# A change to a kernel

A Trainium2 kernel in raw Bass. Each change is traced through the code before it is run; then its result is given, and at the end why.

## The inputs

From the reference program:

~~~python
D_MODEL = 1024
BATCH = 1
SEQ = 512
DEPTH = 1
DEC_BATCH = 8
DEC_SEQ = 4
PAST_LEN = 256
PAGE_SIZE = 128
PLE_DIM = 256
D_FF = 2816
GLA_HEADS = 4
GLA_DK = 64
GLA_DV = 128
GLA_RANK = 16
GLA_GATE_TEMP = 16.0
GLA_CHUNK = 64
SB_HEADS = 8
SB_DH = 64
SB_QBLOCK = 128
SB_BIAS_INIT = -8.0
EPS = 1e-6
GLA_QK_W = GLA_HEADS * GLA_DK
GLA_V_W = GLA_HEADS * GLA_DV
SB_W = SB_HEADS * SB_DH
MIX_WIDTH = GLA_V_W + SB_W
IN_SIZES = (GLA_QK_W, GLA_QK_W, GLA_V_W, GLA_V_W, GLA_RANK, SB_W, SB_W, SB_W)
IN_WIDTH = 2 * GLA_QK_W + 2 * GLA_V_W + GLA_RANK + 3 * SB_W
kernel_name = 'hymba_gla_stickbreak_macaron_decoder_step'
_drawn_inputs = setup_inputs
def setup_inputs(seed: int = 0) -> dict:
    key = jax.random.key(seed)
    ks = jax.random.split(key, 40)
    n_pages = PAST_LEN // PAGE_SIZE
    used = DEC_BATCH * n_pages
    n_pool = used + used // 4
    def nrm(k, shape, scale=1.0):
        return jax.random.normal(k, shape, jnp.float32) * scale
    def gain(k, n):
        return 1.0 + nrm(k, (DEPTH, n), 0.05)
    page_table = jax.random.permutation(ks[0], n_pool)[:used].reshape(DEC_BATCH, n_pages).astype(jnp.int32)
    return {
        'x_prompt': nrm(ks[1], (BATCH, SEQ, D_MODEL)),
        'x_sample': nrm(ks[2], (DEC_BATCH, DEC_SEQ, D_MODEL)),
        'cache_sb_k': nrm(ks[3], (DEPTH, n_pool, PAGE_SIZE, SB_HEADS, SB_DH)),
        'cache_sb_v': nrm(ks[4], (DEPTH, n_pool, PAGE_SIZE, SB_HEADS, SB_DH)),
        'state_gla': nrm(ks[5], (DEPTH, DEC_BATCH, GLA_HEADS, GLA_DK, GLA_DV)),
        'page_table': page_table,
        'p_prompt': nrm(ks[6], (DEPTH, BATCH, SEQ, PLE_DIM)),
        'p_sample': nrm(ks[7], (DEPTH, DEC_BATCH, DEC_SEQ, PLE_DIM)),
        'f1_pre': gain(ks[8], D_MODEL),
        'f1_in': nrm(ks[9], (DEPTH, D_MODEL, 2 * D_FF), D_MODEL ** -0.5),
        'f1_out': nrm(ks[10], (DEPTH, D_FF, D_MODEL), D_FF ** -0.5),
        'f1_post': gain(ks[11], D_MODEL),
        'mix_pre': gain(ks[12], D_MODEL),
        'w_in': nrm(ks[13], (DEPTH, D_MODEL, IN_WIDTH), D_MODEL ** -0.5),
        'gate_w': nrm(ks[14], (DEPTH, GLA_RANK, GLA_QK_W), GLA_RANK ** -0.5),
        'gate_b': nrm(ks[15], (DEPTH, GLA_QK_W), 0.1),
        'gla_norm': gain(ks[16], GLA_DV),
        'sb_norm': gain(ks[17], SB_DH),
        'sb_bias': SB_BIAS_INIT + nrm(ks[28], (DEPTH, SB_HEADS), 0.1),
        'w_out': nrm(ks[18], (DEPTH, MIX_WIDTH, D_MODEL), MIX_WIDTH ** -0.5),
        'mix_post': gain(ks[19], D_MODEL),
        'f2_pre': gain(ks[20], D_MODEL),
        'f2_in': nrm(ks[21], (DEPTH, D_MODEL, 2 * D_FF), D_MODEL ** -0.5),
        'f2_out': nrm(ks[22], (DEPTH, D_FF, D_MODEL), D_FF ** -0.5),
        'f2_post': gain(ks[23], D_MODEL),
        'ple_pre': gain(ks[24], D_MODEL),
        'ple_w_gate': nrm(ks[25], (DEPTH, D_MODEL, D_MODEL), D_MODEL ** -0.5),
        'ple_w_up': nrm(ks[26], (DEPTH, PLE_DIM, D_MODEL), PLE_DIM ** -0.5),
        'ple_post': gain(ks[27], D_MODEL),
    }
def setup_inputs(seed=0):
    import zlib
    import numpy as np
    out = dict(_drawn_inputs(seed))
    spreads = {}
    factors = {'gla_norm': 3.476,
     'sb_bias': 8.0,
     'f2_pre': 2.957,
     'f2_post': 4.226,
     'ple_pre': 19.1,
     'ple_post': 3.482}
    for name, (base, spread) in spreads.items():
        noise = np.random.default_rng([zlib.crc32(name.encode()), seed]).standard_normal(out[name].shape)
        drawn = base * np.exp(spread * noise) if base else spread * noise
        out[name] = __import__('jax').numpy.asarray(drawn.astype(out[name].dtype))
    for name, factor in factors.items():
        out[name] = (out[name] * factor).astype(out[name].dtype)
    return out
~~~

## The kernel

This version passes the check below. Parts that the changes do not touch are left out, as marked.

~~~python
from contextlib import ExitStack
import concourse.bass as bass
from concourse import mybir
F32 = mybir.dt.float32
F32R = mybir.dt.float32r
I32 = mybir.dt.int32
U32 = mybir.dt.uint32
ALU = mybir.AluOpType
ACT = mybir.ActivationFunctionType
P = 128
D_MODEL = 1024
SEQ = 512
# ... lines 13 to 26 left out
GROUPS = (8, 8, 6)
G_FIRST = (0, 8, 16)
G_MAX = max(GROUPS)
PLAIN = 4
BLOCK = 4 * P
N_STEP = F_TILES - PLAIN
SLOT = 8 * 256
# ... lines 34 to 44 left out
class Step:
    def __init__(self, c, i=0):
        self.c, self.i = c, i
        self.n = c + 2 * i
    def parity(self, base):
        return (base + self.c) % 2
    def half(self, base):
        return (base + self.c) // 2 + self.i
def steps(eng, first, end, body):
    pairs = (end - first) // 2
    if pairs > 1:
        with eng.Fori(0, pairs) as i:
            body(Step(first, i))
            body(Step(first + 1, i))
    elif pairs:
        body(Step(first))
        body(Step(first + 1))
    if (end - first) % 2:
        body(Step(end - 1))
def plan():
    at, w, t = {}, 0, 0
    parts = []
    for name in ("f1", "f2"):
        for n, g in enumerate(GROUPS):
# ... lines 69 to 81 left out
def build(nc, a, o):
    at = plan()
    widths = []
    for name in ("f1", "f2"):
        for g in GROUPS:
# ... lines 87 to 93 left out
    with ctx:
# ... lines 95 to 101 left out
        raw = sb("raw", [P, 2, SLOT])
        with nc.sbuf_tensor("w_hi", [P, 2, SLOT], F32R) as w_hi, nc.sbuf_tensor("w_lo", [P, 2, SLOT], F32R) as w_lo:
            pass
        hold_w = sb("hold_w", [P, 2, 2, SLOT])
# ... lines 106 to 175 left out
        sb_z = [scratch(extra_flat, 0, [P, 1280]), raw[:, first_slot, 0:1280], scratch(spare[0], 0, [P, 1280]),
                scratch(extra_flat, 2560, [P, 1280]), scratch(dead, 2560, [P, 1280]), raw[:, other_slot, 0:1280],
# ... lines 178 to 225 left out
        att = [scratch(raw[:, slot, :], KD * P, [P, 8, P]) for slot in (first_slot, other_slot)]
# ... lines 227 to 253 left out
        names = """vec_in x_page_in0 x_page_in1 x_page_in2 x_page_in3 x_page_in4 x_page_in5 x_page_in6 x_page_in7 first_hi first_lo small_in first_in0 first_in1 first_in2 table_in page_in0 page_in1 page_in2 page_in3 page_in4 page_in5 page_in6 page_in7 vpage_in8 vpage_in9 vpage_in10 vpage_in11 vpage_in12 vpage_in13 vpage_in14 vpage_in15
            state_in p_in raw_in0 raw_in1 out_done masks_made pool_step
            split_hi split_lo psum_full psum_free0 psum_free1 vec_ready
            a_hi_ready a_lo_ready sq_ready sq_used rstd_ready
            sum_full sum_free upd_ready x_ready g_ready silu_ready h_raw h_hi_ready h_lo_ready
            p_hi_ready p_lo_ready
            z_full z_out z_masked abs_ready e_ready soft_log sp_ready c_full d_ready w_ready o_full o_out
            setup_new zs_full zs_out n_out
            la_full la_sum la_abs la_log la_soft_ready cum_ready
            eb_ready qe_ready kl_diff kl_exp kl_ready klt_full klt_out klb_ready last_ready
# ... lines 264 to 270 stand in the diff
        page_in = [sig[f"page_in{n}"] for n in range(8)]
        vpage_in = [sig[f"x_page_in{n}" if n < KD else f"vpage_in{n}"] for n in range(16)]
        W0 = {n: v[0] for n, v in at.items()}
        T0 = {n: v[1] for n, v in at.items()}
        SQ_BASE = {0: 0, 1: 8, 3: 15, 5: 21, 7: 28}
        SUMMED = {0: 8, 1: 7, 3: 6, 5: 7, 7: 6}
        A_BASE = [0, 8, 24, 32, 48]
        sum_quad = {0: (T0["f1_up0"] + 1) % 2, 1: (T0["f1_down2"] + KD - 1) % 2, 2: T0["in"] % 2,
                    3: T0["f2_up0"] % 2, 4: T0["f2_up0"] % 2, 5: (T0["f2_down2"] + KD - 1) % 2, 6: T0["gate"] % 2,
                    7: T0["end"] % 2}
        EDGES = {0: "in", 1: "f2_up0", 2: "gate"}
# ... lines 282 to 285 left out
        PLACED = {W0["in"] + 2: (w_extra[:, 2560:2688], w_extra[:, 2688:2816]),
                  W0["rest"]: (w_extra[:, 0:KD * P], w_extra[:, KD * P:2 * KD * P]),
                  W0["gate"] + 1: (h_flat[1][:, 0:SLOT], h_flat[1][:, SLOT:2 * SLOT]),
                  W0["gate"] + 2: slot_pair(W0["embed"]), W0["gate"] + 3: slot_pair(W0["gate"])}
        a_flat = [t_[:].rearrange("p k t -> p (k t)") for t_ in (a_hi, a_lo)]
        for name in ("f1_down2", "f2_down2"):
            for n in range(3):
                PLACED[W0[name] + 5 + n] = tuple(t_[:, 1280 * n:1280 * (n + 1)] for t_ in a_flat)
        tail_flat = b_tail[:].rearrange("p a b k t -> p (a b k t)")
        PLACED[W0["out"] + 2] = (h_flat[0][:, 4 * T:4 * T + SLOT], h_flat[1][:, 0:SLOT])
        PLACED[W0["out"] + 3] = (tail_flat[:, 0:SLOT], tail_flat[:, SLOT:2 * SLOT])
        PLACED[W0["f2_up0"] + 2] = tuple(t_[:, 4 * T:4 * T + SLOT] for t_ in h_flat)
        def placed(name, st):
            w = W0[name] + st.c
            return PLACED.get(w, slot_pair(w)) if isinstance(st.i, int) else slot_pair(w)
        def w_cols(name, first, n):
            part = W0[f"{name}_up0"] % 2
            half, c = (part + first // 4) % 2, first % 4 * BLOCK
            return w_hi[:, half, c:c + n * BLOCK], w_lo[:, half, c:c + n * BLOCK]
        def w_sums(name):
            return hold_w[:, :, W0[f"{name}_up0"] % 2, 3 * BLOCK:4 * BLOCK], sq_flat[:, 0:2 * BLOCK]
        def step_no(name, st):
            base = STEP_FIRST[name[:2]] - PLAIN + G_FIRST[int(name[-1])]
            return base + st.n
# ... lines 310 to 316 left out
        def full(eng, t, quad_free=None):
            eng.wait_ge(sig["psum_full"], t + 1)
        def ticket(st, name):
            base = T0[name]
            return base + st.n, st.parity(base), st.half(base)
        def embed_ticket(s_):
            return T0["embed"] + s_ - 1 if s_ else T0["embed_first"]
# ... lines 324 to 328 left out
        def _(sp):
            def load(w, slot, parts, wait=True):
                if wait:
                    sp.wait_ge(sig["split_lo"], w - 1)
                for dst, src in parts:
                    sp.dma_start(dst, src).then_inc(raw_in[slot], 16)
            def up(name, g0):
                def parts(st, slot):
                    src = a[f"{name}_in"][bass.ds(g0 + st.n, 1)].rearrange("a p n -> p (a n)")
                    return [(raw[:, slot, c * 1024:(c + 1) * 1024], src[:, c * 1024:(c + 1) * 1024]) for c in range(2)]
                return parts
            def down(name, g0, g):
                def parts(st, slot):
                    src = a[f"{name}_out"][bass.ds(st.n, 1)].rearrange("a p n -> p (a n)")
                    n = g * P // 2
                    return [(raw[:, slot, c * n:(c + 1) * n], src[:, g0 * P + c * n:g0 * P + (c + 1) * n]) for c in range(2)]
                return parts
            def packed(src, at_):
                def parts(st, slot):
                    v_ = src[bass.ds(at_(st), 1)].rearrange("a p n -> p (a n)")
                    return [(raw[:, slot, c * 1024:(c + 1) * 1024], v_[:, c * 1024:(c + 1) * 1024]) for c in range(2)]
                return parts
            def stage(name, n, parts, first=0):
                w0 = W0[name]
                steps(sp, first, n, lambda st: load(w0 + st.n, st.parity(w0), parts(st, st.parity(w0))))
            def pages():
# ... lines 355 to 360 left out
                full(sp, T0["rest"] + REST - 1)
# ... lines 362 to 366 left out
                def out_weight(n):
                    w = W0["out"] + n
# ... lines 369 to 393 left out
            stage("f1_up0", GROUPS[0], first, first=2)
            for name in ("f1", "f2"):
                for n, (g0, g) in enumerate(zip(G_FIRST, GROUPS)):
# ... lines 397 to 399 left out
                if name == "f1":
                    stage("in", 2, packed(a["w_in"], lambda st: st.n))
                    w = W0["in"] + 2
                    load(w, w % 2, [(raw[:, w % 2, c * 64:(c + 1) * 64], a["w_glr"][:, c * 64:(c + 1) * 64]) for c in range(2)])
                    for n in range(REST):
                        w = W0["rest"] + n
                        load(w, w % 2, [(raw[:, w % 2, c * 512:(c + 1) * 512], a["w_rest"][n][:, c * 512:(c + 1) * 512])
# ... lines 407 to 411 left out
            w = W0["embed"]
            load(w, w % 2, [(raw[:, w % 2, k * D_MODEL:(k + 1) * D_MODEL], a["ple_w_up"][:, k, :]) for k in range(2)])
# ... lines 414 to 426 left out
        def _(pe):
# ... lines 428 to 480 left out
            def edge_last(b, rhs, n_k, tiles, ready=None):
# ... lines 482 to 484 left out
                weights(W0[name] + c)
                open_ticket(t, quad, use)
                for half in range(2):
# ... lines 488 to 495 left out
                    last.then_inc(sig["psum_full" if half else "half_full"], 1)
            def edge_first(b, stage_no, sums=True):
                name = EDGES[b]
                both = [(ticket(Step(c), name), placed(name, Step(c))) for c in range(2)]
                weights(W0[name] + 1)
                for (t, quad, use), pair in both:
                    open_ticket(t, quad, use)
                for half in range(2):
                    for k in range(KD):
                        pe.wait_ge(sig["a_lo_ready"], A_BASE[stage_no] + 8 * half + k + 1)
                        for (t, quad, use), pair in both:
                            last = dense_half(quad, pair, 2, k, KD, (a_hi, a_lo), half)
                            if half and k == KD - 1:
                                last.then_inc(sig["psum_full"], 1)
# ... lines 510 to 513 left out
            def edge_second(b, width=P):
# ... lines 515 to 517 left out
                weights(W0[name] + 2)
# ... lines 519 to 527 left out
                last.then_inc(sig["psum_full"], 1)
            def product(name, n, tiles, n_k, rhs, ready=None, first=0, loop=None, end=None):
                def body(st, ready=None):
                    t, quad, use = ticket(st, name)
                    weights(W0[name] + st.n)
                    open_ticket(t, quad, use)
                    dense(quad, placed(name, st), tiles, n_k, rhs, ready).then_inc(sig["psum_full"], 1)
                if not first:
                    body(Step(0), ready)
                    first = 1
                if end is None:
                    steps(pe, first, n, body)
                    return
                steps(pe, first, loop, body)
                for c in range(loop, end):
                    body(Step(c))
            def first_up(ready):
                st = Step(0)
                t, quad, use = ticket(st, "f1_up0")
                open_ticket(t, quad, use)
                dense(quad, placed("f1_up0", st), 2, KD, A, ready).then_inc(sig["psum_full"], 1)
                st = Step(1)
                t, quad, use = ticket(st, "f1_up0")
                weights(W0["f1_up0"] + 1)
                open_ticket(t, quad, use)
                dense(quad, placed("f1_up0", st), 2, KD, A, only=0)
                first_sum()
                pe.wait_ge(sig["sum_free"], 1)
                dense(quad, placed("f1_up0", st), 2, KD, A, only=1).then_inc(sig["psum_full"], 1)
# ... lines 557 to 568 left out
            def embed(s_):
                t, slot = embed_ticket(s_), W0["embed"] % 2
                weights(W0["embed"])
# ... lines 572 to 575 left out
                for k in range(2):
                    for c in range(2):
                        for n, (wt, act) in enumerate(((w_hi, p_hi), (w_hi, p_lo), (w_lo, p_hi))):
                            for half in range(2):
                                col = k * D_MODEL + (2 * s_ + c) * P
                                last = mm(PS[:, 4 * (t % 2) + 2 * c + half, 0:HALF], wt[:, slot, col:col + P],
# ... lines 582 to 585 left out
                last.then_inc(sig["psum_full"], 1)
            def plain_end(name):
                st = Step(PLAIN - 1)
                t, quad, use = ticket(st, f"{name}_up0")
                weights(W0[f"{name}_up0"] + st.n)
                open_ticket(t, quad, use)
                dense(quad, placed(f"{name}_up0", st), 2, KD, A, gone=sig["a_gone"]).then_inc(sig["psum_full"], 1)
            def up_mixed(name, first, n):
                f = name[:2]
                def body(st, blocks=None):
                    t, quad, use = ticket(st, name)
                    m = step_no(name, st)
                    def part(slot, b, bank, start, stop):
                        if blocks is not None:
                            pe.wait_ge(sig["t_lo"], blocks + b + 1)
                        wt, act = w_cols(f, slot, 1), B_PAIR[b]
                        for k in range(4):
                            for i, (w_, a_) in enumerate(((wt[0], act[0]), (wt[0], act[1]), (wt[1], act[0]))):
                                last = mm(PS[:, 4 * quad + bank, 0:HALF], w_[:, k * P:(k + 1) * P], a_[:, k, :],
                                          start=(start and k == 0 and i == 0), stop=(stop and k == 3 and i == 2),
                                          skip_group_check=True)
                        return last
                    weights(W0[name] + st.n)
                    open_ticket(t, quad, use)
                    part(0, 0, 0, True, False).then_inc(sig["product_done"], 1)
                    part(1, 1, 2, True, True)
                    part(2, 2, 1, True, True).then_inc(sig["product_done"], 1)
                    pe.wait_ge(sig["mix_lo"], 2 * m + 1)
                    part(4, 3, 3, True, False).then_inc(sig["product_done"], 1)
                    pe.wait_ge(sig["snap_ready"], 3 * m + 1)
                    part(5, 4, 0, False, False).then_inc(sig["product_done"], 1)
                    pe.wait_ge(sig["mix_lo"], 2 * m + 2)
                    pe.wait_ge(sig["snap_ready"], 3 * m + 2)
                    part(6, 5, 3, False, True).then_inc(sig["product_done"], 1)
                    pe.wait_ge(sig["snap_ready"], 3 * m + 3)
                    part(7, 6, 0, False, True).then_inc(sig["psum_full"], 1)
                if first:
                    body(Step(first), 7 * (f == "f2"))
                    first += 1
                steps(pe, first, n, body)
            def ffn(name, b, first):
                up_mixed(f"{name}_up0", PLAIN, GROUPS[0])
                product(f"{name}_down0", KD, 1, GROUPS[0], H, h_tiles(first))
                up_mixed(f"{name}_up1", 0, GROUPS[1])
                product(f"{name}_down1", KD, 1, GROUPS[1], H, h_tiles(first + G_FIRST[1]))
                up_mixed(f"{name}_up2", 0, GROUPS[2])
                product(f"{name}_down2", KD, 1, GROUPS[2], H, h_tiles(first + G_FIRST[2]), loop=5, end=KD - 1)
                edge_last(b, H, GROUPS[2], 1)
            pe.wait_ge(sig["masks_made"], 1)
            first_up(a_tiles(0))
            product("f1_up0", PLAIN - 1, 2, KD, A, first=2)
# ... lines 637 to 640 left out
            def rest_tile(n):
# ... lines 642 to 645 left out
                dense(quad, placed("rest", st), 1, KD, A).then_inc(sig["psum_full"], 1)
# ... lines 647 to 750 left out
            def z_unit(n):
                banks_ = unit_banks(n)
                if n in (0, 1, 3):
                    t = T0["rest"] + REST - (3, 2, None, 1)[n]
# ... lines 755 to 880 left out
            def head_sum(i):
                t = T0["merge"] + i
# ... lines 883 to 899 left out
                last.then_inc(sig["psum_full"], 1)
# ... lines 901 to 908 left out
            def sample_sums():
                pe.wait_ge(psum_free[T0["merge"] % 2], T0["merge"] // 2 + 1)
# ... lines 911 to 917 left out
            for quad in range(2):
                pe.wait_ge(psum_free[quad], (T0["merge"] + 1 - quad) // 2)
# ... lines 920 to 970 left out
            pe.wait_ge(psum_free[(T0["merge"] + 2) % 2], (T0["merge"] + 2) // 2 + 1)
# ... lines 972 to 1001 left out
        def _(act):
            fn = nc.scalar.activation
            def split_into(pair, nxt, name, width):
                w0 = W0[name]
                slot = nxt.parity(w0)
                act.wait_ge(raw_in[slot], 32 * (nxt.half(w0) + slot))
                fn(pair[0][:, 0:width], raw[:, slot, 0:width], ACT.Copy).then_inc(sig["split_hi"], 1)
            def split(st, name, t):
                nxt = Step(st.c + 1, st.i)
                if t is not None:
                    act.wait_ge(sig["psum_full"], t)
                split_into(slot_pair(W0[name] + nxt.c), nxt, name, widths[W0[name] + nxt.c])
            def split_edge(name, c, t):
                st = Step(c)
                act.wait_ge(sig["psum_full"], t)
                split_into(placed(name, st), st, name, widths[W0[name] + c])
# ... lines 1018 to 1075 left out
            def stage(name, n, body, first=0, end=None, follow=None):
                def one(st):
                    t, quad, use = ticket(st, name)
                    split(st, name, t)
                    body(st, t, quad, use)
# ... lines 1081 to 1083 left out
                if end is None:
                    steps(act, first, n - 1, one)
                    if follow is None:
                        one(Step(n - 1))
                    else:
                        t, quad, use = ticket(Step(n - 1), name)
                        act.wait_ge(sig["psum_full"], t)
                        mix_front(follow, Step(0))
                        mix_begin(follow, Step(0))
                        body(Step(n - 1), t, quad, use)
                else:
                    steps(act, first, end, one)
            def up(name):
                def body(st, t, quad, use):
                    up_gate(name, st)
                    up_high(name, st)
                return body
# ... lines 1101 to 1104 left out
            def up_high(name, st):
                n = up_base[name] + st.n
                act.wait_ge(sig["h_raw"], n + 1)
                fn(h_hi[:, bass.ds(st.n, 1), :].rearrange("p a t -> p (a t)"), flat(us),
                   ACT.Copy).then_inc(sig["h_hi_ready"], 1)
            def mix_front(name, st):
                w0, slot = W0[name], st.parity(W0[name])
# ... lines 1112 to 1118 stand in the diff
                    dst = dst.rearrange("p (a n) -> p a n", a=2)
                fn(dst, src, ACT.Copy).then_inc(sig["mix_hi"], 1)
            def snap(name, st, n):
                t, quad, use = ticket(st, name)
                act.wait_ge(sig["product_done"], 5 * step_no(name, st) + (1, 3, 4)[n])
                dst = (s_row[:, 0:HALF], s45, s_row[:, HALF:T])[n]
                src = PS[:, 4 * quad + 1:4 * quad + 4:2, 0:HALF] if n == 1 else PS[:, 4 * quad, 0:HALF]
                fn(dst, src, ACT.Copy).then_inc(sig["snap_ready"], 1)
            def mix_begin(name, st):
                act.wait_ge(sig["psum_full"], ticket(st, name)[0])
                mix_high(name, st, 0)
            def block_high(f, n):
                act.wait_ge(*((sig["b_made"], 8 * f + 8) if n < 2 else (sig["t_made"], 4 * f + 4)))
                fn(B_PAIR[n][0], B_RAW[n], ACT.Copy).then_inc(sig["t_hi"], 1)
            def plain_end(name):
                f, up0, st, first = int(name == "f2"), f"{name}_up0", Step(PLAIN - 1), Step(PLAIN)
                act.wait_ge(sig["psum_full"], ticket(st, up0)[0])
                mix_front(up0, first)
                for n in range(3, 6):
                    act.wait_ge(sig["a_gone"], 3 * f + n - 2)
# ... lines 1139 to 1145 left out
            def up_mixed(name, first, n):
                def body(st, last=False, begun=False):
                    if not begun:
                        snap(name, st, 0)
                    act.wait_ge(sig["product_done"], 5 * step_no(name, st) + 2)
                    nxt = Step(st.c + 1, st.i)
                    if last:
                        split(st, name, None)
                    else:
                        mix_front(name, nxt)
                    snap(name, st, 1)
                    snap(name, st, 2)
                    if not last:
                        mix_high(name, nxt, 0)
                    up_gate(name, st)
                    if not last:
                        act.wait_ge(sig["psum_full"], ticket(nxt, name)[0])
                        mix_high(name, nxt, 1)
                    up_high(name, st)
                if first:
                    body(Step(first), begun=True)
# ... lines 1167 to 1169 left out
                steps(act, first, n - 1, body)
                body(Step(n - 1), last=True)
# ... lines 1172 to 1176 left out
            def down1(j):
                def body(st, t, quad, use):
                    act.wait_ge(psum_free[quad], use + 1)
                    n = SQ_BASE[j] + st.n
                    act.wait_ge(sig["sq_used"], n - 1)
                    fn(sq[:, st.parity(0), :], y[:, bass.ds(st.n, 1)].rearrange("p k a t -> p (k a t)"),
                       ACT.Square).then_inc(sig["sq_ready"], 1)
                return body
            def ffn(name, b, after):
                j = 2 * b + 1
                up_mixed(f"{name}_up0", PLAIN, GROUPS[0])
                stage(f"{name}_down0", KD, down0, follow=f"{name}_up1")
                up_mixed(f"{name}_up1", 0, GROUPS[1])
                stage(f"{name}_down1", KD, lambda st, t, quad, use: None, follow=f"{name}_up2")
                up_mixed(f"{name}_up2", 0, GROUPS[2])
# ... lines 1192 to 1206 left out
            for c0, c1, landed in FIRST:
                act.dma_start(raw[:, 0, c0:c1], a["f1_in"][0][:, c0:c1]).then_inc(landed, 16)
            act.wait_ge(sig["vec_in"], 16)
            for k in range(KD):
# ... lines 1211 to 1213 left out
                if k < 3:
                    c0, c1, landed = FIRST[k]
                    act.wait_ge(landed, 16)
                    fn(w_hi[:, 0, c0:c1], raw[:, 0, c0:c1], ACT.Copy).then_inc(sig["first_hi" if k < 2 else "split_hi"], 1)
                fn(flat(y[:, k]), flat(x[:, k]), ACT.Square).then_inc(sig["sq_ready"], 1)
                if k == 5:
                    split(Step(0), "f1_up0", None)
            norm(0)
            nc.scalar.preload_act_table(ACT.Silu)
            up("f1_up0")(Step(0), *ticket(Step(0), "f1_up0"))
            stage("f1_up0", GROUPS[0], up("f1_up0"), first=1, end=2)
            for n in range(2):
                block_high(0, n)
            stage("f1_up0", GROUPS[0], up("f1_up0"), first=2, end=3)
# ... lines 1228 to 1284 left out
            for n in range(REST):
                if n + 1 < REST:
                    split(Step(n), "rest", T0["rest"] + n)
# ... lines 1288 to 1305 left out
                elif n == 18:
                    for t in (T0["rest"] + 6, T0["rest"] + 7):
# ... lines 1308 to 1331 left out
            def head_square(i):
                if i >= 2:
                    full(act, T0["merge"] + i - 2)
# ... lines 1335 to 1338 left out
            def head_log(i):
                t = T0["merge"] + i
# ... lines 1341 to 1350 left out
            def head_root(i):
                t = T0["merge"] + i
# ... lines 1353 to 1362 left out
            for h in range(SB_HEADS):
# ... lines 1364 to 1375 left out
                if h == 5:
                    act.wait_ge(sig["psum_full"], T0["merge"])
                    split(Step(-1), "out", None)
# ... lines 1379 to 1415 left out
            split_edge("out", 1, T0["merge"])
            split_edge("out", 2, T0["merge"])
# ... lines 1418 to 1424 left out
            for n in range(3):
# ... lines 1426 to 1428 left out
                else:
                    split_edge("f2_up0", n - 1, t)
                out_body(Step(n), t, quad, use)
            split_edge("f2_up0", 2, T0["out"] + 3)
            edge(1, "f2_pre")
            norm(4, 1)
            split_edge("f2_up0", 3, T0["f2_up0"] + 2)
            nc.scalar.preload_act_table(ACT.Silu)
            for c in range(3):
                up("f2_up0")(Step(c), *ticket(Step(c), "f2_up0"))
# ... lines 1439 to 1447 left out
            def between(half, k):
                if half == 0 and k in (1, 3):
                    e_tiles(k // 2)
                if half == 0 and k == 4:
                    split_edge("gate", 1, T0["f2_down2"] + KD)
                    e_tiles(2)
                    e_tiles(3)
                if half and k == 2:
                    split_edge("gate", 2, T0["embed"] + 3)
# ... lines 1457 to 1459 left out
            for n in range(3):
                t, quad, use = ticket(Step(n), "gate")
                if n == 1:
                    split_edge("gate", 3, T0["gate"] + 2)
# ... lines 1464 to 1481 left out
        def _(dve):
            v = nc.vector
            def split_into(pair, nxt, name, width):
                w0 = W0[name]
                slot = nxt.parity(w0)
                dve.wait_ge(sig["split_hi"], w0 + nxt.n + 1)
                v.tensor_tensor(pair[1][:, 0:width], raw[:, slot, 0:width], pair[0][:, 0:width].bitcast(F32),
                                ALU.subtract).then_inc(sig["split_lo"], 1)
            def split(st, name):
                nxt = Step(st.c + 1, st.i)
                split_into(slot_pair(W0[name] + nxt.c), nxt, name, widths[W0[name] + nxt.c])
            def split_edge(name, c):
                st = Step(c)
                split_into(placed(name, st), st, name, widths[W0[name] + c])
# ... lines 1496 to 1504 left out
            def edge_x(b, half, k):
                n, tok = 16 * b + 8 * half + k, slice(half * HALF, (half + 1) * HALF)
                dve.wait_ge(sig["upd_ready"], n + 1)
                v.tensor_tensor(x[:, k, half, :], work[:, k % 2, tok], x[:, k, half, :], ALU.add).then_inc(sig["x_ready"], 1)
# ... lines 1509 to 1513 left out
            def edge_add(b, half, k):
# ... lines 1515 to 1519 left out
                ins = v.tensor_tensor(sum_sq[:, tok], y[:, 0, half, :] if k == 1 else sum_sq[:, tok], y[:, k, half, :],
                                      ALU.add)
# ... lines 1522 to 1547 left out
            def stage(name, n, body, first=0, end=None, follow=None):
                def one(st):
                    t, quad, use = ticket(st, name)
                    split(st, name)
                    body(st, t, quad, use)
# ... lines 1553 to 1555 left out
                if end is None:
                    steps(dve, first, n - 1, one)
                    if follow is None:
                        one(Step(n - 1))
                    else:
                        mix_front(follow, Step(0))
                        mix_low(follow, Step(0), 0)
                        body(Step(n - 1), *ticket(Step(n - 1), name))
                else:
                    steps(dve, first, end, one)
            def up(name, j):
                def body(st, t, quad, use):
                    out_of(name, j, st, t, quad, use)
                    dve.wait_ge(psum_free[quad], use + 1)
                    dve.wait_ge(sig["silu_ready"], up_base[name] + st.n + 1)
                    v.tensor_tensor(us, us, gs, ALU.mult).then_inc(sig["h_raw"], 1)
                    up_low(name, st)
                return body
# ... lines 1574 to 1578 left out
                v.tensor_tensor(us, banks(quad, 2, 2), r, ALU.mult).then_inc(psum_free[quad], 1)
            def up_low(name, st):
                dve.wait_ge(sig["h_hi_ready"], up_base[name] + st.n + 1)
                hs = bass.ds(st.n, 1)
                v.tensor_tensor(h_lo[:, hs, :].rearrange("p a t -> p (a t)"), flat(us),
                                h_hi[:, hs, :].bitcast(F32).rearrange("p a t -> p (a t)"),
                                ALU.subtract).then_inc(sig["h_lo_ready"], 1)
# ... lines 1586 to 1604 stand in the diff
                hi, lo = w_cols(name[:2], 4 + 2 * n, 2)
                hi = hi.bitcast(F32)
                if n == 0:
                    hi, lo = [t_.rearrange("p (a n) -> p a n", a=2) for t_ in (hi, lo)]
                v.tensor_tensor(lo, w_sums(name[:2])[n], hi, ALU.subtract).then_inc(sig["mix_lo"], 1)
            def up_mixed(name, first, n):
                def body(st, last=False):
                    t, quad, use = ticket(st, name)
                    m, h, nxt = step_no(name, st), up_base[name] + st.n, Step(st.c + 1, st.i)
                    if last:
                        split(st, name)
                    else:
                        mix_front(name, nxt)
                    dve.wait_ge(sig["product_done"], 5 * m + 5)
                    dve.wait_ge(sig["snap_ready"], 3 * m + 3)
                    v.tensor_tensor(gs, s_row.rearrange("p (a t) -> p a t", a=2), banks(quad, 2, 2),
                                    ALU.add).then_inc(sig["g_ready"], 1)
                    if not last:
                        mix_low(name, nxt, 0)
                    full(dve, t)
                    dve.wait_ge(sig["h_lo_ready"], h)
                    v.tensor_tensor(us, PS[:, 4 * quad:4 * quad + 1, 0:HALF].broadcast_to([P, 2, HALF]), s45,
                                    ALU.add).then_inc(psum_free[quad], 1)
                    dve.wait_ge(psum_free[quad], use + 1)
                    dve.wait_ge(sig["silu_ready"], h + 1)
                    v.scalar_tensor_tensor(us, us, -1.0, gs, ALU.mult, ALU.mult).then_inc(sig["h_raw"], 1)
                    if not last:
                        mix_low(name, nxt, 1)
                    up_low(name, st)
                if first:
                    body(Step(first))
# ... lines 1636 to 1638 left out
                steps(dve, first, n - 1, body)
                body(Step(n - 1), last=True)
            def block_values(f):
                for k in range(KD):
                    c = VEC[f"f{f + 1}_pre"] + k
                    v.scalar_tensor_tensor(flat(y[:, k]), flat(x[:, k]), vec[:, c:c + 1], flat(rstd[:, 0]), ALU.mult,
                                           ALU.mult).then_inc(sig["b_made"], 1)
            def block_low(f, n):
                dve.wait_ge(sig["t_hi"], 7 * f + n + 1)
                v.tensor_tensor(B_PAIR[n][1], B_RAW[n], B_PAIR[n][0].bitcast(F32), ALU.subtract).then_inc(sig["t_lo"], 1)
            def block_differences(f):
                b11, b12, b22 = b_part[11], b_part[12], b_part[22]
                v.tensor_tensor(b11, b11, b12, ALU.subtract).then_inc(sig["t_made"], 1)
                dve.wait_ge(sig["t_made"], 4 * f + 1)
                v.tensor_tensor(b12, b22, b12, ALU.subtract).then_inc(sig["t_made"], 1)
            def block_sums(f):
                b21 = b_part[21]
                dve.wait_ge(sig["t_made"], 4 * f + 2)
                v.scalar_tensor_tensor(t2_raw, b_part[11], -1.0, b_part[22], ALU.mult,
                                       ALU.subtract).then_inc(sig["t_made"], 1)
                dve.wait_ge(sig["t_made"], 4 * f + 3)
                v.scalar_tensor_tensor(b21, t2_raw, -1.0, b21, ALU.mult, ALU.subtract).then_inc(sig["t_made"], 1)
            def plain_end(name, j):
                f, up0, st, first = int(name == "f2"), f"{name}_up0", Step(PLAIN - 1), Step(PLAIN)
# ... lines 1663 to 1674 left out
            def down1(st, t, quad, use):
                full(dve, t)
                yt = y[:, bass.ds(st.n, 1)].rearrange("p k a t -> p (k a) t")
                v.tensor_tensor(yt, banks(quad, 0, 2), yt, ALU.add).then_inc(psum_free[quad], 1)
# ... lines 1679 to 1684 left out
            def down_half(b):
                name, c = LAST[b]
                t, quad, use = ticket(Step(c), name)
                def out(half):
# ... lines 1689 to 1693 left out
                    v.tensor_tensor(yt, half_bank(quad, 0, half), yt, ALU.add).then_inc(
# ... lines 1695 to 1706 left out
            def ffn(name, b, after):
                up_mixed(f"{name}_up0", PLAIN, GROUPS[0])
                stage(f"{name}_down0", KD, lambda st, t, quad, use: None, follow=f"{name}_up1")
                up_mixed(f"{name}_up1", 0, GROUPS[1])
                stage(f"{name}_down1", KD, down1, follow=f"{name}_up2")
                up_mixed(f"{name}_up2", 0, GROUPS[2])
# ... lines 1713 to 1728 left out
            for k in range(KD):
                input_tile(k, "f1_pre")
                if k < 3:
                    c0, c1, _ = FIRST[k]
                    dve.wait_ge(sig["first_hi" if k < 2 else "split_hi"], k + 1 if k < 2 else 1)
                    v.tensor_tensor(w_lo[:, 0, c0:c1], raw[:, 0, c0:c1], w_hi[:, 0, c0:c1].bitcast(F32),
                                    ALU.subtract).then_inc(sig["first_lo" if k < 2 else "split_lo"], 1)
            split(Step(0), "f1_up0")
            for k in range(1, KD):
# ... lines 1738 to 1740 left out
                v.tensor_tensor(sum_sq[:], flat(y[:, 0]) if k == 1 else sum_sq[:], flat(y[:, k]), ALU.add).then_inc(
                    sig["sq_used"], 2 if k == 1 else 1)
            dve.wait_ge(sig["rstd_ready"], 1)
            up("f1_up0", 0)(Step(0), *ticket(Step(0), "f1_up0"))
            block_values(0)
            stage("f1_up0", GROUPS[0], up("f1_up0", 0), first=1, end=2)
# ... lines 1747 to 1749 left out
            stage("f1_up0", GROUPS[0], up("f1_up0", 0), first=2, end=3)
# ... lines 1751 to 1776 left out
            def log_decays():
                for p in range(2):
                    dve.wait_ge(sig["la_full"], p + 1)
                    v.tensor_scalar(la_raw[p].rearrange("p (a t) -> p a t", a=2), PS[:, 2 + 4 * p:4 + 4 * p, 0:HALF],
                                    vec[:, 64 + p:65 + p], None, ALU.add).then_inc(sig["la_sum"], 1)
                    dve.wait_ge(sig["la_sum"], p + 1)
                    v.scalar_tensor_tensor(la_soft[p], la_raw[p], -1.0, la_raw[p], ALU.mult, ALU.max).then_inc(sig["la_abs"], 1)
                for p in range(2):
# ... lines 1785 to 1788 left out
                    for c in range(N_CH):
                        tok = slice(c * P, (c + 1) * P)
                        v.tensor_tensor_scan(cum[:, p, tok], ones[:], la_raw[p][:, tok], 0.0, ALU.mult, ALU.add)
                    v.tensor_tensor_scan(cum[:, p, SEQ:T], scan_keep[:], la_raw[p][:, SEQ:T], 0.0, ALU.mult,
                                         ALU.add).then_inc(sig["cum_ready"], 1)
# ... lines 1794 to 1864 left out
            def chunk_states(p):
# ... lines 1866 to 1868 left out
                for c in range(1, N_CH):
                    dve.wait_ge(sig["state_ready"], N_CH * p + c)
                    v.scalar_tensor_tensor(state[p][:, c, :], state[p][:, c - 1, :], decay_last[:, p, c:c + 1],
                                           PS[:, 7, c * P:(c + 1) * P], ALU.mult, ALU.add).then_inc(sig["state_ready"], 1)
            def sample_states(p, part):
                dve.wait_ge(sig["sn_full"], 4 * p + part + 1)
                dve.wait_ge(sig["sn_decayed"], p + 1)
                for hh in range(2):
# ... lines 1877 to 1879 left out
                    ins = v.tensor_tensor(st_, src, st_, ALU.add)
# ... lines 1881 to 1888 left out
            for n in range(REST):
                if n + 1 < REST:
                    split(Step(n), "rest")
# ... lines 1892 to 1937 left out
            def softplus(n, z_, s_):
                dve.wait_ge(sig["soft_log"], n + 1)
                v.scalar_tensor_tensor(s_, z_, 0.0, s_, ALU.max, ALU.add).then_inc(sig["sp_ready"], 1)
# ... lines 1941 to 1966 left out
            def sample_logits():
                dve.wait_ge(sig["setup_new"], 2)
                dve.wait_ge(sig["z_full"], TURN + 1)
                v.scalar_tensor_tensor(z_past.rearrange("p (a n) -> p a n", a=2),
                                       PS[:, unit_banks(TURN)[0], :].rearrange("p (a n) -> p a n", a=2), SB_DH ** -0.5,
                                       cols.unsqueeze(1).broadcast_to([P, 2, 256]), ALU.mult,
                                       ALU.add).then_inc(sig["zs_out"], 1)
                dve.wait_ge(sig["zs_full"], 1)
                v.scalar_tensor_tensor(z_new, PS[new, 7, 0:256], SB_DH ** -0.5, cols[new, :], ALU.mult,
                                       ALU.add).then_inc(sig["zs_out"], 1)
                dve.wait_ge(sig["zs_out"], 2)
                v.tensor_tensor(z_new, z_new, neg_cols.rearrange("p g k n -> p (g k n)"), ALU.add).then_inc(sig["z_masked"], 1)
# ... lines 1979 to 1981 left out
            def out_low(c):
                w = W0["out"]
                dve.wait_ge(sig["split_hi"], w + 1)
                cols_ = slice(c * SLOT // 2, (c + 1) * SLOT // 2)
                ins = v.tensor_tensor(w_lo[:, w % 2, cols_], raw[:, w % 2, cols_], w_hi[:, w % 2, cols_].bitcast(F32),
# ... lines 1987 to 2070 left out
            for c in range(3):
                split_edge("f2_up0", c)
            edge(1, "mix_post", "f2_pre", 3, mix_half)
            n, t, quad, use = F_TILES, *ticket(Step(0), "f2_up0")
# ... lines 2075 to 2088 left out
            split_edge("f2_up0", 3)
# ... lines 2090 to 2092 left out
            up("f2_up0", 4)(Step(1), *ticket(Step(1), "f2_up0"))
# ... lines 2094 to 2096 left out
            up("f2_up0", 4)(Step(2), *ticket(Step(2), "f2_up0"))
# ... lines 2098 to 2150 left out
            for half in range(2):
                dve.wait_ge(sig["rstd_ready"], 2 * 7 + half)
                for k in range(KD + 1):
# ... lines 2154 to 2160 left out
                    if k:
                        dve.wait_ge(sig["upd_ready"], n)
                        xt = x[:, k - 1, half, :]
                        v.tensor_tensor(xt, final[(k - 1) % 2], xt, ALU.add).then_inc(sig["x_ready"], 1)
# ... lines 2165 to 2169 left out
        def _(pool):
# ... lines 2171 to 2190 left out
            def add_square(j, k):
# ... lines 2192 to 2196 left out
                else:
                    pool.wait_ge(sig["sq_used"], n)
                    g.tensor_tensor(sum_sq[:], sum_sq[:], sq[:, k % 2, :], ALU.add).then_inc(sig["sq_used"], 1)
# ... lines 2200 to 2215 left out
            then(g.tensor_tensor(nn, level_mask[0:N_SAMPLE, 0, 0:N_SAMPLE], level_mask[0:N_SAMPLE, 1, 0:N_SAMPLE], ALU.add))
            then(g.tensor_scalar(nn, nn, -MASKED, MASKED, ALU.mult, ALU.add))
# ... lines 2218 to 2223 left out
            then(g.tensor_tensor(head_mask[:], row_head[:, 0], row_head[:, 1], ALU.add))
            then(g.tensor_tensor(head_mask[:], head_mask[:], row_head[:, 2], ALU.add))
            then(g.tensor_tensor(head_mask[:], head_mask[:], row_head[:, 3], ALU.add))
            picks = ident[:].rearrange("p (b h t) -> p b h t", b=4, h=SB_HEADS)
            then(g.tensor_tensor(row_pick[:], picks[:, :, 0], picks[:, :, 1], ALU.add))
            for h in range(2, SB_HEADS):
                then(g.tensor_tensor(row_pick[:], row_pick[:], picks[:, :, h], ALU.add))
# ... lines 2231 to 2236 stand in the diff
            old = a["state_gla"][0].rearrange("b (p h) d v -> p (h d) b v", p=2)
            new_out = o[6][0].rearrange("b (p h) d v -> p (h d) b v", p=2)
            state_out = o[4][0, 0].rearrange("(p h) d v -> p (h d) v", p=2)
            for p in range(2):
                pool.dma_start(state_old[p], old[p]).then_inc(sig["state_in"], 16)
            full(pool, T0["in"] + 1)
            for n in (1, 0):
# ... lines 2244 to 2266 left out
            for t in (T0["rest"] + 14, T0["rest"] + 15):
                pool.wait_ge(psum_free[t % 2], t // 2 + 1)
            pool.dma_start(o[2], proj[:, SK:SK + 4].rearrange("p k a t -> p k (a t)")).then_inc(sig["k_stored"], 16)
            t = T0["rest"] + REST - 1
# ... lines 2271 to 2297 left out
            for p in range(4):
                then(g.tensor_copy(bias_cols[:, :, p].rearrange("p g (h n) -> p g h n", h=2),
                                   bias[:, 2 * p:2 * p + 2].unsqueeze(1).unsqueeze(3).broadcast_to([P, 2, 2, 4 * DEC_SEQ])))
            pool.sem_inc(sig["setup_new"], 1)
            pool.wait_ge(sig["nat_out"], N_CH)
            pool.dma_start(o[3][0, 0].rearrange("(c p) h d -> p c (h d)", p=P), v_nat[:]).then_inc(sig["v_stored"], 16)
            pool.dma_start(o[5][0].rearrange("b t h d -> (b t) (h d)"), new_nat[:, 1, :]).then_inc(sig["nat_stored"], 16)
# ... lines 2305 to 2312 stand in the diff
         (1, DEC_BATCH, DEC_SEQ, SB_HEADS, SB_DH), (1, DEC_BATCH, GLA_HEADS, GLA_DK, GLA_DV)]
def kernel(**inputs):
    import numpy as np
    import concourse.bacc as bacc
    from concourse.bass_utils import run_bass_kernel_spmd
    i = {n: np.asarray(v) for n, v in inputs.items()}
    def columns(prompt, sample):
# ... lines 2320 to 2326 left out
    for f in ("f1", "f2"):
        tiles = i[f"{f}_in"][0].reshape(KD, P, 2, F_TILES, P)
        blocks_ = tiles.reshape(2, 4, P, 2, F_TILES, P).transpose(4, 2, 3, 0, 1, 5).reshape(F_TILES, P, 4, BLOCK)
        data[f"{f}_in"] = np.concatenate([tiles[:, :, :, :PLAIN].transpose(3, 1, 0, 2, 4).reshape(PLAIN, P, SLOT),
                                          blocks_[PLAIN:, :, (0, 1, 3, 2)].reshape(-1, P, SLOT)])
# ... lines 2332 to 2363 left out
~~~

## The check

Each version is built for the chip and then run in the instruction-level simulator with its race detector on. The run must end, and the outputs must be finite and agree with the reference within bounds. A version can fail by a data race, a semaphore race, a deadlock, NaN or inf, wrong values, a read of memory that it has not written, or a refusal by the build. The simulator fills memory that was never written with NaN and refuses most reads of bytes that still belong to an earlier tile.

## Change 1, to the kernel above

~~~diff
--- before.py
+++ after.py
@@ -264,7 +264,7 @@
             lev_diff lev_exp lev_q lev_k lev_full att_out u_full state_ready
             og_full og_out wide_out on_full on_out sn_full sn_decayed sn_out
             gv_full gv_out so_out q_zero diag_half qz_ready k_stored v_stored nat_stored state_stored new_stored m_mid pg_ready pg_sig pg_out gg_ready m_sq m_norm m_ready sp_high_ready sp_low_ready sum_r_made nat_full nat_out ms_sq ms_sum ms_free ms_norm ms_ready half_full half_free y_half edge_sq pre_sq pre_add pre_ready pg_half
-            product_done snap_ready w_added mix_hi mix_lo b_made t_made t_hi t_lo a_gone""".split()
+            product_done snap_ready w_added w_paired mix_hi mix_lo b_made t_made t_hi t_lo a_gone""".split()
         sig = {n: sem(n) for n in names}
         raw_in = [sig["raw_in0"], sig["raw_in1"]]
         psum_free = [sig["psum_free0"], sig["psum_free1"]]
@@ -1112,7 +1112,9 @@
                 act.wait_ge(raw_in[slot], 32 * (st.half(w0) + slot))
                 fn(w_cols(name[:2], 0, 3)[0], raw[:, slot, 0:3 * BLOCK], ACT.Copy).then_inc(sig["split_hi"], 1)
             def mix_high(name, st, n):
-                act.wait_ge(sig["w_added"], 4 * step_no(name, st) + 3 + n)
+                act.wait_ge(sig["w_added"], 2 * step_no(name, st) + 1 + n)
+                if n:
+                    act.wait_ge(sig["w_paired"], 2 * step_no(name, st) + 2)
                 src = w_sums(name[:2])[n]
                 dst = w_cols(name[:2], 4 + 2 * n, 2)[0]
                 if n == 0:
@@ -1586,19 +1588,16 @@
             def mix_front(name, st):
                 w0, slot, m = W0[name], st.parity(W0[name]), step_no(name, st)
                 dve.wait_ge(raw_in[slot], 32 * (st.half(w0) + slot))
-                w11, w12, w22, w21 = [raw[:, slot, n * BLOCK:(n + 1) * BLOCK] for n in range(4)]
+                w11, w12 = [raw[:, slot, n * BLOCK:(n + 1) * BLOCK] for n in range(2)]
                 (first, later) = w_sums(name[:2])
-                s1, s2, s4, s3 = first[:, 0], first[:, 1], later[:, 0:BLOCK], later[:, BLOCK:2 * BLOCK]
-                if not isinstance(m, int) or m:
-                    dve.wait_ge(sig["mix_lo"], 2 * m)
-                v.tensor_tensor(s1, w21, w22, ALU.add).then_inc(sig["w_added"], 1)
-                v.tensor_tensor(s3, w11, w21, ALU.add).then_inc(sig["w_added"], 1)
-                dve.wait_ge(sig["w_added"], 4 * m + 1)
+                s1, s2, s4 = first[:, 0], first[:, 1], later[:, 0:BLOCK]
+                dve.wait_ge(sig["w_paired"], 2 * m + 1)
                 v.tensor_tensor(s2, s1, w11, ALU.add).then_inc(sig["w_added"], 1)
-                dve.wait_ge(sig["w_added"], 4 * m + 3)
+                dve.wait_ge(sig["w_added"], 2 * m + 1)
                 v.tensor_tensor(s4, s2, w12, ALU.add).then_inc(sig["w_added"], 1)
                 hi, lo = w_cols(name[:2], 0, 3)
                 dve.wait_ge(sig["split_hi"], w0 + st.n + 1)
+                dve.wait_ge(sig["w_paired"], 2 * m + 2)
                 v.tensor_tensor(lo, raw[:, slot, 0:3 * BLOCK], hi.bitcast(F32), ALU.subtract).then_inc(sig["split_lo"], 1)
             def mix_low(name, st, n):
                 dve.wait_ge(sig["mix_hi"], 2 * step_no(name, st) + n + 1)
@@ -2231,6 +2230,22 @@
             then(g.memset(scan_keep[:], 1.0))
             then(g.memset(scan_keep[:, 0:N_SAMPLE:DEC_SEQ], 0.0))
             pool.sem_inc(sig["masks_made"], 1)
+            def mix_pairs(name, first, n):
+                def body(st):
+                    w0, slot, m = W0[name], st.parity(W0[name]), step_no(name, st)
+                    pool.wait_ge(raw_in[slot], 32 * (st.half(w0) + slot))
+                    w11, w22, w21 = [raw[:, slot, b * BLOCK:(b + 1) * BLOCK] for b in (0, 2, 3)]
+                    (early, later) = w_sums(name[:2])
+                    if not isinstance(m, int) or m:
+                        pool.wait_ge(sig["mix_lo"], 2 * m)
+                    g.tensor_tensor(early[:, 0], w21, w22, ALU.add).then_inc(sig["w_paired"], 1)
+                    g.tensor_tensor(later[:, BLOCK:2 * BLOCK], w11, w21, ALU.add).then_inc(sig["w_paired"], 1)
+                pool.wait_ge(sig["psum_full"], T0[name] + first - 1)
+                body(Step(first))
+                steps(pool, first + 1, n, body)
+            mix_pairs("f1_up0", PLAIN, GROUPS[0])
+            mix_pairs("f1_up1", 0, GROUPS[1])
+            mix_pairs("f1_up2", 0, GROUPS[2])
             for k in range(SUMMED[1]):
                 add_square(1, k)
             pool.wait_ge(sig["sum_full"], 5)
@@ -2305,8 +2320,11 @@
             pool.wait_ge(sig["state_stored"], 16 * 2)
             for j in (3, 5, 7):
                 if j == 5:
+                    mix_pairs("f2_up0", PLAIN, GROUPS[0])
                     pool.wait_ge(sig["t_lo"], 7 + 5)
                     pool.dma_start(p_raw, a["p"]).then_inc(sig["p_in"], 16)
+                    mix_pairs("f2_up1", 0, GROUPS[1])
+                    mix_pairs("f2_up2", 0, GROUPS[2])
                 for k in range(SUMMED[j]):
                     add_square(j, k)
 _OUTS = [(P, KD, T), None, (P, 4, T), (1, 1, SEQ, SB_HEADS, SB_DH), (1, 1, GLA_HEADS, GLA_DK, GLA_DV),
~~~

### Trace

**Step 1. The hunks.**
- Names: adds semaphore `w_paired`.
- ACT `mix_high`: `w_added` now counts 2 per step instead of 4; for n=1 it also waits on `w_paired`.
- DVE `mix_front`: loses the s1 and s3 adds and the `mix_lo` wait; gains `w_paired` waits at 2m+1 and 2m+2.
- Pool, after `masks_made`: new `mix_pairs` reads `raw` blocks 0, 2, 3 and writes `early[:, 0]` and `later[:, BLOCK:2*BLOCK]`; three f1 calls.
- Pool, `j == 5`: f2_up0 pairs before the `p_raw` DMA, the two other f2 groups after it.

**Step 2. Names and operand legality.** The printed names come to roughly 155 with the new one. Each Pool add has two fp32 [128, 512] SBUF inputs and an SBUF output. None touches PSUM, which the Trainium skill forbids to GpSimd. The blocks are `w11`=0, `w22`=2, `w21`=3, the old unpacking order (w11, w12, w22, w21). So s1 = w21+w22 and s3 = w11+w21 are unchanged. The arithmetic holds.

**Step 3. Are the `w_added` counts consistent?** DVE increments twice per step, s2 then s4. Take m=0: the s4 add waits for 1, `mix_high` n=0 waits for 1, and n=1 waits for 2. At m=1 the values are 3, 3, 4. At the last step of f1, m=21, they are 43, 43, 44. f2 continues from whatever `STEP_FIRST` gives; its line is not printed, but every rule uses the same m. With N_STEP=18 mixed steps per stage (22 tiles less 4), f1's last m is really 17, since `step_no` subtracts PLAIN; the last values are therefore 35, 35, 36. The form stays one-to-one.

**Step 4. Does ACT see both halves of each source?** For n=0 it reads s1 and s2. `w_added` ≥ 2m+1 follows s2, and s2 waited on `w_paired` ≥ 2m+1, hence s1 is complete. For n=1 it reads s4 and s3; `w_added` covers s4 and the explicit `w_paired` ≥ 2m+2 covers s3. `mix_low` follows `mix_hi`, so DVE inherits both.

**Step 5. Can `w_paired` be met by the wrong add?** Both increments come from Pool in program order. Each core takes instructions first in, first out, and completion needs all eight, so the first add completes first. Neither Pool add reads the other's output, so the skill's warning about consecutive Pool instructions has no object here.

**Step 6. Does Pool overwrite sums still in use?** Pool at step m waits `mix_lo` ≥ 2m. For m=1 that is 2: both `mix_low` reads of step 0 are complete, and each came after its ACT copy. DVE dropped that wait, but s2 waits for `w_paired` 2m+1, which Pool could issue only after `mix_lo` 2m. s4 follows s2. At m=0 there is no earlier step, and `isinstance(m, int)` skips the wait. For f2's first m, the wait asks for all of f1's low parts, already made.

**Step 7. Does `raw` stay intact for Pool?** Loading w waits `split_lo` ≥ w-1, so w-2 has been split. In a mixed step `split_lo` comes from the final subtract, now behind `w_paired` ≥ 2m+2. Both Pool reads are therefore over before the slot is reloaded. Pool's own load wait for f1_up0 step 4 is slot 0, half 2, value 64: loads of w=2 and w=4 give 32 each, while w=0 used other semaphores. Step 5 is slot 1, half 2, value 96: w=1, 3, 5. No later load can fill either count early.

**Step 8. Does s1 land on live weights?** `w_sums` first uses columns 1536:2048 of slot `part`. In f1, slot 0 last held plain step 2 in full. Pool waits `psum_full` ≥ 0+4-1 = 3, so ticket 2 has finished. For f1_up1 the wait is T0-1, so seven down0 tickets are complete; step 6 of down0 was the last in that slot, and down weights are at most 1024 columns wide. f1_up2 is alike. For f2_up0 the bound T0+3 covers steps 0 to 2. The new entry wait closes this.

**Step 9. Is `sq_flat` free for s3?** ACT squares into `sq` in the later down stages, and Pool consumes them in `add_square(1, k)`, which now stands after all f1 pairs. For f2, Pool's own `add_square(3, k)` precedes its pairs, and the f2 entry wait puts three up tickets behind the edge. The squares for j=5 follow f2_up2's mixed steps. Within the mixed steps only the sums use it, guarded by Step 6.

**Step 10. Do loops and waits turn over?** f1_up0: Pool does 4, then 5, 6, 7. DVE does 4 in `plain_end` and the next three from bodies 4, 5, 6. f1_up1: Pool does 0, a three-trip loop over 1..6, then 7. f1_up2: 0, a two-trip loop over 1..4, then 5. For step 7 Pool needs `mix_low` of step 6, done in body 5; DVE asks for pair 7 in body 6. Each wait points backwards. At a group's start Pool needs T0-1 tickets, while DVE's `follow` runs `mix_front` before handling the final down ticket; PE completes the earlier ones without it.

**Step 11. Does the reordered `p_raw` load strand anyone?** Pool now issues it only after f2_up0's step-7 pairs, which need DVE to have run body 5. If ACT or DVE waited on `p_in` between body 4 and body 5, a cycle would form. The wait `t_lo` ≥ 12 suggests that `p_raw` reuses a block buffer, so its reader may come early. The reader of `p_in`, and three lines after `body(Step(first))` on both engines, are left out. No printed instruction waits for it before the embed work, so this stays open. Placing the `t_lo` wait after the pairs does avoid blocking DVE's step-4 `mix_front`.

**Step 12. Pool's other duties.** In f1 the new calls precede only `add_square(1, ...)`, whose squares arise after f1_up2. In f2 the same holds for j=5. Moving them behind the pairs withholds nothing printed that the pairs need.

**Step 13. Weighing.** Data, counts and reuse all close. The riskiest new access is Pool's write of s1 into the weight slot, closed by `pool.wait_ge(sig["psum_full"], T0[name] + first - 1)` with the `mix_lo` wait. The remaining danger is a hang through the delayed `p_raw` load if its reader sits inside f2_up0. The printed lines show no such wait, so the forecast is a pass with that reservation.

Verdict before the run: it passes the check (chance of passing: 62 in 100).

### Result

The version passed the check. It also gave the right result on a Trainium2 chip.

## Why change 1 passed

A near version failed with a data race:

~~~text
RaceCondition: Single-core race (core 0)
READ(w_hi) without proper synchronization with prior op WRITE(hold_w) which is Pool instruction #58, but this READ is only synchronized with Pool instructions through #9.
Prior Instruction I-12228 :  PL TensorTensor wait:S[raw_in0]>=64 out=[dt.float32@hold_w_set+1536:[[8192, 128], [1, 512]]] in=[dt.float32@raw_set+1536:[[4096, 128], [1, 512]], dt.float32@raw_set+1024:[[4096, 128], [1, 512]]] op=AluOpType.add  update:S[w_paired]++1
[cut]
~~~

From that version to this one:

~~~diff
--- before.py
+++ after.py
@@ -2241,4 +2241,5 @@
                     g.tensor_tensor(early[:, 0], w21, w22, ALU.add).then_inc(sig["w_paired"], 1)
                     g.tensor_tensor(later[:, BLOCK:2 * BLOCK], w11, w21, ALU.add).then_inc(sig["w_paired"], 1)
+                pool.wait_ge(sig["psum_full"], T0[name] + first - 1)
                 body(Step(first))
                 steps(pool, first + 1, n, body)
~~~

The risky access is Pool's first `early[:, 0]` write for step `PLAIN`. `w_sums` puts it in the `w_hi` half of `hold_w`, slot 0, columns 1536 to 2047. Plain step 2 still uses those columns as weights.

At m = 0 the `mix_lo` wait is skipped. `raw_in0` ≥ 64 shows only that load w=4 landed. That load waited for `split_lo` ≥ 3, so w=2 had been split, but PE may still be multiplying with it.

`pool.wait_ge(sig["psum_full"], T0[name] + first - 1)` asks for 0 + 4 - 1 = 3. Ticket 2 raises the count to 3 with its last matmul, and the skill states that matmuls complete in program order.

The near version lacks exactly that wait. Its message names the Pool add with `wait:S[raw_in0]>=64`, output `hold_w_set+1536` and `w_paired`, against a read of `w_hi`. The reader is cut from the message; it is likely PE's plain step 2 matmul.

The deciding rule comes from the code: a landed load orders the split, not the PE reads. Before the change DVE wrote s1 itself, in a queue where its step 2 body reads ticket 2's banks; the lines that would show the wait ordering its first write are left out.

The trace in hindsight. The forecast was right. Step 8 decided it: it names the live weights in slot 0, computes the wait as 3 and ties it to ticket 2. Step 6 closes the later steps through `mix_lo`.

Step 3 is false at "At the last step of f1, m=21": there are 22 - 4 = 18 mixed steps, so the last m is 17 and the waits are 35, 35 and 36, as the same step then says.

Step 11 rested on left-out lines for the `p_in` reader. The pass shows that the delayed `p_raw` load does not hang, and the chip run also finished with the right result. Step 9 leaned on unprinted edge code for `sq_flat`; the simulator found no race there.

To carry over. When a write into a reused weight slot moves to another engine, check that the new engine's own waits cover the last matmul reading those columns, directly or through what the signalling engine had waited for, especially on the first trip where the loop's own wait is skipped. A wait on the next load's landing covers only what that load waited for.
